# A change to a kernel

A Trainium2 kernel in raw Bass. Each change is traced through the code before it is run; then its result is given, and at the end why.

## The inputs

From the reference program:

~~~python
D_MODEL = 1024
BATCH = 1
SEQ = 256
DEPTH = 2
N_HEADS = 16
HEAD_DIM = D_MODEL // N_HEADS
N_MIXERS = 2
DILATED_GROUPS = ((128, 1), (512, 4), (2048, 16))
N_DIL_GROUPS = len(DILATED_GROUPS)
N_KV_HEADS = 4
Q_PER_KV = N_HEADS // N_KV_HEADS
Q_BLOCK = 128
GRID_W = 64
ROPE_THETA = 10000.0
D_FF = (7 * D_MODEL) // 2
N_EXPERTS = 8
TOP_K = 2
N_MOD = 6
EPS = 1e-6
NEG_INF = -1e30
kernel_name = 'hybrid_dilated_axial_moe_encoder'
_drawn_inputs = setup_inputs
def setup_inputs(seed: int = 0) -> dict:
    key = jax.random.key(seed)
    ks = jax.random.split(key, 18)
    f32 = jnp.float32
    D = D_MODEL
    def nrm(k, shape, fan_in):
        return jax.random.normal(k, shape, f32) * (fan_in ** -0.5)
    return {
        'x': jax.random.normal(ks[0], (BATCH, SEQ, D), f32),
        'c': jax.random.normal(ks[1], (BATCH, D), f32),
        'mod_w': nrm(ks[2], (DEPTH, D, N_MOD * D), D),
        'mod_b': 0.02 * jax.random.normal(ks[3], (DEPTH, N_MOD * D), f32),
        'norm_g': 1.0 + 0.02 * jax.random.normal(ks[4], (DEPTH, 4, D), f32),
        'l0_w_in': nrm(ks[5], (D, N_DIL_GROUPS * 3 * D), D),
        'l0_w_out': nrm(ks[6], (D, D), D),
        'l0_ffn_w_gate': nrm(ks[7], (D, D_FF), D),
        'l0_ffn_w_up': nrm(ks[8], (D, D_FF), D),
        'l0_ffn_w_down': nrm(ks[9], (D_FF, D), D_FF),
        'l1_w_in': nrm(ks[10], (D, D + 2 * N_KV_HEADS * HEAD_DIM), D),
        'l1_q_norm_g': 1.0 + 0.02 * jax.random.normal(ks[11], (HEAD_DIM,), f32),
        'l1_k_norm_g': 1.0 + 0.02 * jax.random.normal(ks[12], (HEAD_DIM,), f32),
        'l1_w_out': nrm(ks[13], (D, D), D),
        'l1_router_w': nrm(ks[14], (D, N_EXPERTS), D),
        'l1_exp_w_gate': nrm(ks[15], (N_EXPERTS, D, D_FF), D),
        'l1_exp_w_up': nrm(ks[16], (N_EXPERTS, D, D_FF), D),
        'l1_exp_w_down': nrm(ks[17], (N_EXPERTS, D_FF, D), D_FF),
    }
def setup_inputs(seed=0):
    import zlib
    import numpy as np
    out = dict(_drawn_inputs(seed))
    spreads = {}
    factors = {'l1_q_norm_g': 3.654, 'l1_k_norm_g': 3.653}
    for name, (base, spread) in spreads.items():
        noise = np.random.default_rng([zlib.crc32(name.encode()), seed]).standard_normal(out[name].shape)
        drawn = base * np.exp(spread * noise) if base else spread * noise
        out[name] = __import__('jax').numpy.asarray(drawn.astype(out[name].dtype))
    for name, factor in factors.items():
        out[name] = (out[name] * factor).astype(out[name].dtype)
    return out
~~~

## The kernel

This version passes the check below. Parts that the changes do not touch are left out, as marked.

~~~python
from contextlib import ExitStack
import numpy as np
import concourse.bass as bass
from concourse import mybir
F32 = mybir.dt.float32
F32R = mybir.dt.float32r
BF16 = mybir.dt.bfloat16
I32 = mybir.dt.int32
ALU = mybir.AluOpType
ACT = mybir.ActivationFunctionType
AX = mybir.AxisListType.X
DGE_RING = 3072
# ... lines 13 to 19 left out
P = 128
D = 1024
T = 256
NT = T // P
KC = D // P
# ... lines 25 to 31 left out
NE = 8
# ... lines 33 to 35 left out
EPS = 1e-6
BIG = 1e30
BANK = 512
RAW = 6
FIRST = 10
SPL = 3
MRAW = 4
TILE = 2048
M_QKV = 0
N_QKV_HALF = NG * 3 * 2
M_WO0 = M_QKV + 2 * N_QKV_HALF
M_FFN = M_WO0 + 4
NHALF = FF // 256
M_IN1 = M_FFN + 3 * NHALF
N_IN1 = 6
V_FFN = 6
M_WO1 = M_IN1 + N_IN1
# ... lines 53 to 106 left out
    for tt in range(NT):
# ... lines 108 to 124 left out
def build(nc, dram, out):
    ctx = ExitStack()
    with ctx:
        def sb(name, shape, dt=F32):
            return ctx.enter_context(nc.sbuf_tensor(name, shape, dt))
        def sem(name):
            return ctx.enter_context(nc.semaphore(name))
# ... lines 132 to 137 left out
        xo = sb("xo", [P, NT, D])
# ... lines 139 to 147 left out
        acol = sb("acol", [P, 4, KC])
        gcol = sb("gcol", [P, 4, KC])
        ss = sb("ss", [P, 8, NT])
        rms = sb("rms", [P, 8, NT])
        rstd = sb("rstd", [P, 8, NT])
# ... lines 153 to 156 left out
        ht = arena[:, 0:KC * T].rearrange("p (k t) -> p k t", k=KC)
# ... lines 158 to 175 left out
        hhi = sb("hhi", [P, BANK], F32R)
        hlo = sb("hlo", [P, BANK], F32R)
# ... lines 178 to 185 left out
        hhb = sb("hhb", [P, 4, P], F32R)
# ... lines 187 to 195 left out
        rt = arena[:, 8960:9600]
        rw = sb("rw", [P, KC, NE])
# ... lines 198 to 203 stand in the diff
        den = sb("den", [P, 32])
        rden = sb("rden", [P, 32])
        R = {name: 16 * n for n, name in enumerate((
            "L", "eq", "cand", "oh1", "l2", "oh2", "mask", "gate", "rank", "tmp", "tmp2", "gt2", "pair"))}
# ... lines 208 to 223 left out
        ps = ctx.enter_context(nc.psum_tensor("ps", [P, 8 * BANK], F32))
        def bank(b, a=0, z=BANK):
            return ps[:, b * BANK + a:b * BANK + z]
# ... lines 227 to 230 left out
        zeroed = sem("zeroed")
# ... lines 232 to 241 left out
        mcol_done = sem("mcol_done")
        turned = sem("turned")
        cols = sem("cols")
        c_act = sem("c_act")
        sq_done = sem("sq_done")
        rs_done = sem("rs_done")
        sqrt_done = sem("sqrt_done")
        hroot = sem("hroot")
        acol_done = sem("acol_done")
        xn_done = sem("xn_done")
        xT_done = sem("xT_done")
        ht_done = sem("ht_done")
        htv_done = sem("htv_done")
# ... lines 255 to 262 left out
        x_new = sem("x_new")
# ... lines 264 to 312 left out
        def shift_of(k):
            return mcol[:, (k // 2) * 6 + (k % 2) * 3, :]
# ... lines 315 to 320 left out
            return vcol[:, at:at + KC]
        first_slots = [raw[SPL + i // 2][:, i % 2 * D:i % 2 * D + D] for i in range(2 * SPL)] + [m[:, :] for m in mraw]
# ... lines 323 to 329 stand in the diff
        @block.sync
        def _(sp):
# ... lines 332 to 340 left out
            def qkv_group(half, g, rr, tiles=range(6)):
                for n in range(3):
                    for c in range(2):
                        if n * 2 + c not in tiles:
                            continue
                        fetch(M_QKV + n * 2 + c, rr, columns(w_in, half * 512 + g * 3 * D + n * D + c * 256),
# ... lines 347 to 440 left out
            for c in range(4):
                sp.wait_ge(x_new, 7 + c // 2)
# ... lines 443 to 447 left out
        def _(pool):
            def fetch_vector(layer, v):
                for kc in range(KC):
                    waits(pool, mod_used, 48 * layer + 8 * v + kc - MRAW + 1)
                    src = dram["mod_w"][layer, kc * P:(kc + 1) * P, bass.ds(v * D, D)]
# ... lines 453 to 463 left out
        def _(act):
            def high(s, rr=0):
                act.wait_ge(landed[s % RAW], 16 * (s // RAW + 1) + 16 * rr)
                waits(act, hi_used, s - SPL + 1 + 6 * rr)
                waits(act, lo_done, s - SPL + 1 + 6 * rr)
                act.activation(whi[s % SPL][:, :], raw[s % RAW][:, :], ACT.Copy).then_inc(hi_done, 1)
            def squares(c, srcs, wait_for=None):
                act.activation(warm[:, :], ones[:, 0:1], ACT.Sqrt)
# ... lines 472 to 492 stand in the diff
                            act.wait_ge(htv_done, 2 * k + q - 1)
                        act.activation(ahi[:, 2 * q:2 * q + 2, :], ht[:, 2 * q:2 * q + 2, :],
                                       ACT.Copy).then_inc(ahi_done, 1)
            def gate_row(k):
                act.wait_ge(gbp_done, k + 1)
                act.activation(gb[:, :], ps[:, 4 * BANK:6 * BANK], ACT.Copy).then_inc(gb_done, 1)
# ... lines 499 to 504 left out
                act.dma_start(gq[:, n, :], dram[name].rearrange("(a d) -> a d", a=1).broadcast_to([P, DH]))\
                   .then_inc(setup, 16)
# ... lines 507 to 512 stand in the diff
            high(0)
            modulated(0)
            for s in range(1, SPL):
                high(s)
# ... lines 517 to 519 left out
            for half in range(2):
                for k in range(N_QKV_HALF):
# ... lines 522 to 524 left out
                    if n == 0:
                        ins = act.activation(QT[:, g, 2 * c:2 * c + 2, :], src, ACT.Copy, scale=float(DH) ** -0.5)
# ... lines 527 to 532 left out
                    high(k + SPL, 3 * half)
# ... lines 534 to 536 left out
                for t in range(12):
                    if t < 8:
                        act.wait_ge(nm_done, 8 * half + t + 1)
                        for r in range(2):
                            ins = act.activation(SB[t % 3][:, r, :], SB[t % 3][:, r, :], ACT.Exp,
                                                 bias=nm[:, 2 * t + r:2 * t + r + 1],
                                                 accum_out=den[:, 2 * t + r:2 * t + r + 1])
                        ins.then_inc(e_done, 1)
                    if 2 <= t <= 9:
                        u = t - 2
                        act.wait_ge(pt_done, 8 * half + u + 1)
                        act.activation(PT[:, u % 2, :, :].rearrange("p r k -> p (r k)"), ps[:, 4 * BANK:6 * BANK],
                                       ACT.Copy).then_inc(pte_a, 1)
                    if t >= 5 and t % 2:
                        jp = (t - 5) // 2
                        act.wait_ge(pv_done, 8 * half + 2 * jp + 2)
                        act.activation(oT[:, bass.ds(half * 4 + jp, 1), :].rearrange("p a t -> p (a t)"),
                                       bank(6 + jp % 2, 0, T), ACT.Copy).then_inc(o_done, 1)
            def mixer_out(at, m, sub, pairs):
                for q in range(2, 4):
                    turned_high(q, pairs - 6 + 2 * q)
                for j in range(3):
# ... lines 559 to 565 stand in the diff
            def before_channel(sub):
                squares(2 + 2 * sub, [xs[:, tt, :] for tt in range(NT)], [(x_new, 2 * sub + tt + 1) for tt in range(NT)])
# ... lines 568 to 573 stand in the diff
                act.activation(sgl, bank(4), ACT.Silu).then_inc(silu_done, 1)
            def hidden_high(f):
# ... lines 576 to 581 left out
            def dense_step(f, s, rr):
                dense_high(f - 1, s + 6 * rr)
                silu(f, s + 1 + 6 * rr)
                high(s + SPL, rr)
                high(s + 1 + SPL, rr)
                high(s + 2 + SPL, rr)
            silu(0, M_FFN + 1)
            high(M_FFN + SPL)
            high(M_FFN + 1 + SPL)
            with act.Fori(0, (NHALF - 2) // 4) as i:
                for k in range(4):
                    dense_step(4 * i + k + 1, M_FFN + 2 + 3 * k, 2 * i)
            dense_step(NHALF - 1, M_FFN + 3 * NHALF - 4, 0)
# ... lines 595 to 603 stand in the diff
                    if k:
                        act.wait_ge(rope, 2 + (k - 1) * ROPE_TILE)
                    act.activation(t2[:, 0].rearrange("p t h d -> p (t h d)"), bank(k % 2), ACT.Square)
                act.activation(qkv[:, :, k * 256:k * 256 + 256], bank(k % 2).rearrange("p (t c) -> p t c", t=NT),
                               ACT.Copy).then_inc(in1_evac, 1)
                high(M_IN1 + k + SPL)
                if k < 5:
                    act.wait_ge(rope, 3 + k * ROPE_TILE)
                    act.activation(hs1[:, 0, k], hs1[:, 1, k], ACT.Sqrt).then_inc(hroot, 1)
            for q in range(6):
                act.wait_ge(pt_done, 16 + q + 1)
                src = bank(4 + q % 2)
                if q < 4:
                    ins = act.activation(QT1[:, 2 * q:2 * q + 2, :], src, ACT.Copy, scale=float(DH) ** -0.5)
# ... lines 618 to 620 left out
            for t in range(20):
                if t < 16:
                    u = t
                    act.wait_ge(nm_done, 16 + u + 1)
                    for r in range(2):
                        ins = act.activation(P1[:, u % 3, r * T:r * T + T], bank(2 * (u % 2) + r, 0, T), ACT.Exp,
                                             bias=nm[:, 2 * u + r:2 * u + r + 1],
# ... lines 628 to 631 left out
                if t >= 5 and t % 2:
                    i = (t - 5) // 2
                    act.wait_ge(pv_done, 16 + 2 * i + 2)
                    act.activation(oT[:, i, :], bank(6 + i % 2, 0, T), ACT.Copy).then_inc(o_done, 1)
# ... lines 636 to 641 stand in the diff
                act.wait_ge(gath, unit)
                waits(act, glo_done, earlier)
                for kc in range(KC):
                    ins = act.activation(dst[:, kc, :], ps[:, b * BANK + kc * n:b * BANK + (kc + 1) * n], ACT.Identity,
                                         bias=shift_of(3)[:, kc:kc + 1], scale=acol[:, 3, kc:kc + 1])
# ... lines 647 to 661 left out
            def step(q, i, before, rr=0, tiles=6, aside=None, early=None, left=None):
                s, kind = tile_of(q, i), PASSES[q]
                high(s + SPL, rr)
                if left is not None:
                    act.wait_ge(w_used, s)
                    act.activation(ye, ps[:, 0:2 * BANK], ACT.Copy).then_inc(ye_done, 1)
# ... lines 668 to 694 left out
            def expert_pass(q, p=0, final=False):
# ... lines 696 to 709 left out
                act.activation(ye, ps[:, 0:2 * BANK], ACT.Copy).then_inc(ye_done, 1)
# ... lines 711 to 723 left out
            act.activation(ye, ps[:, 0:2 * BANK], ACT.Copy).then_inc(ye_done, 1)
# ... lines 725 to 732 left out
        def _(pe):
# ... lines 734 to 758 left out
            def columns_by_tokens(b, s, rr=0, stage=None):
                ready(s, rr)
                for c in range(2):
                    for kc in range(KC):
                        if stage is not None and c == 0 and kc % 2 == 0:
                            pe.wait_ge(alo_done, 4 * stage + kc // 2 + 1)
# ... lines 765 to 784 stand in the diff
                for kc in range(KC):
                    ins = pe.matmul(bank(b, kc, kc + 1), acc[:, kc * P:(kc + 1) * P], ones[:, 0:1], start=True, stop=True)
                ins.then_inc(colsum, 1)
            def spread_gate(sub):
                pe.wait_ge(dg_done, sub + 1)
                for kc in range(KC):
                    ins = pe.matmul(ps[:, 4 * BANK + kc * P:4 * BANK + (kc + 1) * P], ones, dg[:, kc * P:(kc + 1) * P],
                                    start=True, stop=True)
                ins.then_inc(gbp_done, 1)
            def idle_products(b, events, n=4):
                for s, value in events:
                    pe.wait_ge(s, value)
                    for _ in range(n):
                        pe.matmul(bank(b), zb[:, :], zb[:, :].unsqueeze(1).broadcast_to([P, BANK // P, P]),
                                  start=True, stop=True, skip_group_check=True)
            def through_boundary(sub):
# ... lines 801 to 814 stand in the diff
            def out_part(k, m, sub, j, tt):
                if tt == 0:
                    pe.wait_ge(alo_done, 4 * k + j + 1)
                    ready(m + j)
                    if j == 3:
                        spread_gate(sub)
                for n in range(2):
                    for kk in range(2):
                        kc = 2 * j + kk
                        ins = products(bank(2 * tt + n), act_T(kc, tt * P, tt * P + P),
                                       weights(m + j, kk * D + n * BANK, kk * D + n * BANK + BANK),
# ... lines 826 to 830 left out
            def mixer_out(k, m, sub, done):
                for part in range(done, 4 * NT):
                    out_part(k, m, sub, part // NT, part % NT)
# ... lines 834 to 854 left out
            for half in range(2):
# ... lines 856 to 880 left out
                for t in range(11):
# ... lines 882 to 898 left out
                    if t >= 3:
# ... lines 900 to 903 left out
                        if u == 2:
                            pe.wait_ge(mcol_done, 2 * half + 4)
                        for c, (kt, g) in enumerate(((0, 0), (1, 0), (tt, 1), (tt, 2))):
                            for r in range(2):
                                j = 2 * jp + r
                                ins = pe.matmul(ps[64 * r:64 * r + DH, (6 + jp % 2) * BANK + tt * P:
                                                   (6 + jp % 2) * BANK + tt * P + P],
                                                V0[:, kt, g, j * DH:j * DH + DH], PT[:, u % 2, r, c * P:c * P + P],
                                                start=(c == 0), stop=(c == 3))
                        ins.then_inc(pv_done, 1)
                    if t == 8:
# ... lines 915 to 921 stand in the diff
            def hidden_T(f):
                pe.wait_ge(h_ready, f + 1)
# ... lines 924 to 926 left out
            def down_tile(f, s, rr, last=False):
                pe.wait_ge(hlo_done, f + 1)
                ready(s, rr)
                for tt in range(NT):
                    for n in range(2):
                        for k in range(2):
                            fc = 2 * k + tt
                            ins = products(bank(2 * tt + n), (hhi[:, fc * P:fc * P + P], hlo[:, fc * P:fc * P + P]),
                                           weights(s, k * D + n * BANK, k * D + n * BANK + BANK), False, last and k == 1,
# ... lines 936 to 939 left out
            def dense_step(f, s, rr, V=None):
# ... lines 941 to 943 left out
                columns_by_tokens(5, s + 1, rr)
                down_tile(f - 1, s + 2, rr)
# ... lines 946 to 953 stand in the diff
                for k in range(4):
                    dense_step(4 * i + k + 1, M_FFN + 2 + 3 * k, 2 * i, V_FFN + 2 * i + k // 2 if k % 2 else None)
            dense_step(NHALF - 1, M_FFN + 3 * NHALF - 4, 0)
            pe.wait_ge(h_ready, NHALF)
# ... lines 958 to 965 stand in the diff
                tokens_by_columns(k % 2, M_IN1 + k, 0, 3 if k == 0 else None)
            idle_products(6, [(rope, ROPE_END - n) for n in (9, 7, 5, 3, 1)], 3)
# ... lines 968 to 977 left out
            def scores(u):
# ... lines 979 to 983 left out
                for r in range(2):
                    ins = pe.matmul(bank(2 * (u % 2) + r, 0, T), QT1[64 * r:64 * r + 64, i, tt * P:tt * P + P],
# ... lines 986 to 988 left out
            for t in range(19):
# ... lines 990 to 999 left out
                if t >= 16:
                    out_part(4, M_WO1, 2, (t - 16) // NT, (t - 16) % NT)
                if t < 15:
                    scores(t + 1)
                if t >= 3:
# ... lines 1005 to 1008 left out
                    for r in range(2):
                        for tk in range(NT):
                            at = D + NKV * DH + i // 2 * DH
                            ins = pe.matmul(ps[64 * r:64 * r + DH, (6 + i % 2) * BANK + tt * P:
                                               (6 + i % 2) * BANK + tt * P + P],
# ... lines 1014 to 1016 left out
            mixer_out(4, M_WO1, 2, 3)
            through_boundary(2)
# ... lines 1019 to 1030 stand in the diff
            pe.wait_ge(route, R_CHOSEN)
            mask = [rt[:, R["mask"] + tt * NE:R["mask"] + tt * NE + NE] for tt in range(NT)]
            for at, first, second in ((0, ones, ones), (NE, upper, None), (2 * NE, ones, upper)):
                pe.matmul(bank(5, at, at + NE), first, mask[0], start=True, stop=second is None)
                if second is not None:
                    ins = pe.matmul(bank(5, at, at + NE), second, mask[1], start=False, stop=True)
            ins.then_inc(counted, 1)
            def gather_block(sel, n, b):
                for kc in range(KC):
                    for tt in range(NT):
                        ins = pe.matmul(ps[:, b * BANK + kc * n:b * BANK + (kc + 1) * n], xo[:, tt, kc * P:(kc + 1) * P],
# ... lines 1042 to 1063 left out
            def expert_tiles(q, ba, bb, s, rr, between=None):
                for k in range(2):
                    if k and between:
                        between()
                    high, low = [], []
# ... lines 1069 to 1086 left out
            def downs(q, i, s, rr, after=None):
# ... lines 1088 to 1092 left out
                if wide:
                    pe.wait_ge(gb_copied, steps_b(*after) + 1)
                    pe.wait_ge(ub_copied, steps_b(*after) + 1)
                for k in range(2):
                    high, low = [], []
# ... lines 1098 to 1209 left out
        def _(dve):
            def low(s, rr=0):
                dve.wait_ge(hi_done, s + 1 + 6 * rr)
                waits(dve, w_used, s - SPL + 1 + 6 * rr)
                dve.tensor_tensor(wlo[s % SPL][:, :], raw[s % RAW][:, :], whi[s % SPL][:, :].bitcast(F32),
                                  ALU.subtract).then_inc(lo_done, 1)
            def mod_tile(V, kc):
# ... lines 1217 to 1224 left out
                if kc == 0:
                    waits(dve, colsum, V)
                    dve.tensor_scalar(acc[:, :], src, c, None, ALU.mult).then_inc(mod_used, 1)
                else:
                    dve.wait_ge(mod_used, 8 * V + kc)
                    dve.scalar_tensor_tensor(acc[:, :], src, c, acc[:, :], ALU.mult, ALU.add).then_inc(mod_used, 1)
            def mod_store(V, b=7):
# ... lines 1232 to 1250 stand in the diff
                dve.wait_ge(acol_done, k + 1)
                for q in (2, 3):
                    dve.wait_ge(xT_done, 4 * k + q + 1)
                    for j in range(2):
                        kc = 2 * q + j
                        ins = dve.tensor_scalar(ht[:, kc, :], bank(turned_bank(k, q), j * T, j * T + T),
                                                acol[:, k, kc:kc + 1], shift_of(k)[:, kc:kc + 1], ALU.mult, ALU.add)
                    ins.then_inc(htv_done, 1)
            def low_stationary(k):
                for q in range(4):
                    dve.wait_ge(ahi_done, 4 * k + q + 1)
                    dve.tensor_tensor(alo[:, 2 * q:2 * q + 2, :], ht[:, 2 * q:2 * q + 2, :],
                                      ahi[:, 2 * q:2 * q + 2, :].bitcast(F32), ALU.subtract).then_inc(alo_done, 1)
            def diagonals(sub):
                dve.wait_ge(mcol_done, sub // 2 * 6 + sub % 2 * 3 + 3)
                dve.tensor_tensor(gcol[:, sub, :], gate_of(sub), norm_of(sub, 1), ALU.mult).then_inc(gcol_done, 1)
                dve.wait_ge(gcol_done, sub + 1)
                for kc in range(KC):
# ... lines 1269 to 1283 stand in the diff
                mod_tile(0, kc)
            dve.wait_ge(turned, 1)
            dve.tensor_copy(vcol[:, 0:64], bank(4, 0, 64))
            dve.tensor_copy(bcol[:, :], bank(4, 128, 224)).then_inc(cols, 1)
            dve.wait_ge(cols, 1)
            mod_store(0)
            for kc in range(KC):
# ... lines 1291 to 1293 left out
                if kc == 3:
                    low(0)
            mod_store(1)
            modulation(0)
            modulated(0)
            low_stationary(0)
            for s in range(1, SPL):
                low(s)
# ... lines 1302 to 1305 left out
            for half in range(2):
# ... lines 1307 to 1315 left out
                dve.tensor_scalar(cst[:, C_DIST:NCONST], cst[:, C_DIST:NCONST], 1.0 / 16, None,
                                  ALU.mult).then_inc(dist_ok, 1)
# ... lines 1318 to 1321 left out
                for t in range(9):
                    if t < 8:
# ... lines 1324 to 1328 left out
                        for r in range(2):
                            dve.scalar_tensor_tensor(SB[u % 3][:, r, :], cst[:, at:at + SEEN], -slope(2 * jp + r),
                                                     bank(2 * (u % 2) + r), ALU.mult, ALU.add).then_inc(sb_done, 1)
# ... lines 1332 to 1335 left out
                    if t >= 1:
                        u = t - 1
                        dve.wait_ge(e_done, 8 * half + u + 1)
                        dve.reciprocal(rden[:, 2 * u:2 * u + 2], den[:, 2 * u:2 * u + 2]).then_inc(rd_done, 1)
                        dve.wait_ge(rd_done, 8 * half + u + 1)
                        for r in range(2):
                            ins = dve.tensor_scalar(SB[u % 3][:, r, :], SB[u % 3][:, r, :],
                                                    rden[:, 2 * u + r:2 * u + r + 1], None, ALU.mult)
                        ins.then_inc(pn_done, 1)
            def mixer_out(k, m, c, sub):
                for q in range(2, 4):
                    turned_low(k, q)
                diagonals(sub)
# ... lines 1349 to 1361 stand in the diff
                dve.wait_ge(w_used, used)
                dve.tensor_tensor(hsb, sgl, bank(5), ALU.mult).then_inc(h_ready, 1)
# ... lines 1364 to 1366 left out
            def dense_step(f, s, rr, V=None, between=()):
                low(s + SPL, rr)
# ... lines 1369 to 1373 left out
                low(s + 1 + SPL, rr)
                for k in between[2:4]:
                    mod_tile(V, k)
                low(s + 2 + SPL, rr)
                for k in between[4:]:
                    mod_tile(V, k)
            low(M_FFN + SPL)
            hidden(0, M_FFN + 2)
            low(M_FFN + 1 + SPL)
            with dve.Fori(0, (NHALF - 2) // 4) as i:
                for k in range(4):
                    V = V_FFN + 2 * i + k // 2
                    dense_step(4 * i + k + 1, M_FFN + 2 + 3 * k, 2 * i, V, range(6, KC) if k % 2 else range(6))
                    if k % 2:
# ... lines 1388 to 1400 stand in the diff
                ins.then_inc(rope, 1)
                dve.wait_ge(rope, step[0])
            for tt in range(NT):
                for n in range(2):
# ... lines 1405 to 1407 left out
                    dve.tensor_tensor(cg[:, tt, n, :], gq[:, n, :], cst[:, C_COS + tt * DH:C_COS + tt * DH + DH], ALU.mult)
                    for c in range(2):
                        ins = dve.tensor_tensor(so[:, :, c, :], g[:, :, 1 - c, :], sn[:, :, c, :], ALU.mult)
            chain(ins)
            for k in range(N_IN1):
                if k < 5:
# ... lines 1414 to 1416 left out
                    chain(dve.tensor_reduce(hs1[:, 2, k], t2[:, 0], AX, ALU.add))
                    chain(dve.tensor_scalar(hs1[:, 1, k], hs1[:, 2, k], 1.0 / DH, EPS, ALU.mult, ALU.add))
                low(M_IN1 + k + SPL)
                if k < 5:
                    dve.wait_ge(hroot, k + 1)
                    chain(dve.reciprocal(hs1[:, 2, k], hs1[:, 0, k]))
# ... lines 1423 to 1434 left out
                    else:
                        dst = t1[:, :, D:D + 2 * NKV * DH].rearrange("p t (h c d) -> p t h c d", h=NKV, c=2)
                        for c in range(2):
                            ins = dve.tensor_tensor(dst[:, :, :, c, :], qk, t2[:, 1], ALU.add)
                        chain(ins)
            assert step[0] == ROPE_END, step
            for t in range(19):
                if t < 16:
                    u = t
                    dve.wait_ge(s_done, 16 + u + 1)
                    src = ps[:, 2 * (u % 2) * BANK:2 * (u % 2) * BANK + 2 * BANK].rearrange("p (r c) -> p r c", r=2)
                    dve.tensor_reduce(nm[:, 2 * u:2 * u + 2], src[:, :, 0:T], AX, ALU.max, negate=True).then_inc(nm_done, 1)
                if 1 <= t <= 16:
                    u = t - 1
                    dve.wait_ge(e_done, 16 + u + 1)
                    dve.reciprocal(rden[:, 2 * u:2 * u + 2], den[:, 2 * u:2 * u + 2]).then_inc(rd_done, 1)
                    dve.wait_ge(rd_done, 16 + u + 1)
                    for r in range(2):
                        pr = P1[:, u % 3, r * T:r * T + T]
                        ins = dve.tensor_scalar(pr, pr, rden[:, 2 * u + r:2 * u + r + 1], None, ALU.mult)
                    ins.then_inc(pn_done, 1)
                if 2 <= t <= 17:
                    u = t - 2
                    dve.wait_ge(pt_done, 22 + u + 1)
# ... lines 1459 to 1469 stand in the diff
                    ins = dve.tensor_scalar(Selb[:, tt, :], iota[:, 0:HP], v[tt], None, ALU.is_equal)
                ins.then_inc(sel_done, 1)
            made = [0]
            def routing(ins):
                made[0] += 1
                ins.then_inc(route, 1)
                dve.wait_ge(route, made[0])
            def r3(name):
                return rt[:, R[name]:R[name] + 16].rearrange("p (t e) -> p t e", t=NT)
            def per_tile(at):
                return rt[:, at:at + 2]
            def spread(v):
                return v.unsqueeze(2).broadcast_to([P, NT, NE])
            def over_tiles(v):
# ... lines 1484 to 1490 stand in the diff
                routing(dve.tensor_tensor(r3("cand"), r3("eq"), over_tiles(desc), ALU.mult))
                routing(dve.tensor_reduce(per_tile(fx), r3("cand"), AX, ALU.max))
                routing(dve.tensor_tensor(r3(oh), over_tiles(desc), spread(per_tile(fx)), ALU.is_equal))
                if oh == "oh1":
                    routing(dve.scalar_tensor_tensor(rt[:, R["l2"]:R["l2"] + 16], rt[:, R["oh1"]:R["oh1"] + 16], -BIG,
                                                     rt[:, R["L"]:R["L"] + 16], ALU.mult, ALU.add))
            routing(dve.tensor_tensor(r3("mask"), r3("oh1"), r3("oh2"), ALU.add))
# ... lines 1498 to 1500 left out
            dve.wait_ge(counted, 1)
            routing(dve.scalar_tensor_tensor(rt[:, R["rank"]:R["rank"] + 16], bank(5, NE, 3 * NE), 1.0,
                                             rt[:, R["mask"]:R["mask"] + 16], ALU.add, ALU.mult))
            routing(dve.tensor_scalar(rt[:, R["rank"]:R["rank"] + 16], rt[:, R["rank"]:R["rank"] + 16], -1.0, None, ALU.add))
            slots([rt[:, R["rank"] + tt * NE:R["rank"] + tt * NE + 1] for tt in range(NT)])
            dve.tensor_tensor(fold, ident[:, 0:HP], ident[:, HP:P], ALU.add).then_inc(fold_done, 1)
            experts = cst[:, C_EI:C_EI + NE]
            order = cst[:, C_ORDER:C_ORDER + NE]
            def by_place(v):
                return v.unsqueeze(1).broadcast_to([P, NE, NE])
            def square(v):
                return v.rearrange("p (a e) -> p a e", a=NE)
            def tiled(v, n=NE):
                return v.rearrange("p (t q) -> p t q", t=NT)
            def routing_gates():
                dve.wait_ge(e_gate, 1)
                routing(dve.tensor_scalar(per_tile(R_G2), per_tile(R_E), 1.0, None, ALU.add))
                routing(dve.reciprocal(per_tile(R_G1), per_tile(R_G2)))
                routing(dve.tensor_tensor(per_tile(R_G2), per_tile(R_E), per_tile(R_G1), ALU.mult))
                routing(dve.tensor_tensor(r3("gate"), r3("oh1"), spread(per_tile(R_G1)), ALU.mult))
                routing(dve.tensor_tensor(r3("gt2"), r3("oh2"), spread(per_tile(R_G2)), ALU.mult))
                routing(dve.tensor_tensor(r3("gate"), r3("gate"), r3("gt2"), ALU.add))
            def routing_order():
                routing(dve.scalar_tensor_tensor(key, bank(5, 0, NE), float(NE), desc, ALU.mult, ALU.add))
                routing(dve.memset(key[:, 0:1], -1.0))
                routing(dve.tensor_tensor(square(above), by_place(key),
                                          key.unsqueeze(2).broadcast_to([P, NE, NE]), ALU.is_gt))
                routing(dve.tensor_reduce(place, square(above), AX, ALU.add))
# ... lines 1529 to 1532 left out
                dve.tensor_copy(ids[0:1, 0:NE], idf[0:1, 0:NE]).then_inc(routed, 1)
# ... lines 1534 to 1558 left out
            def routing_extra():
# ... lines 1560 to 1570 left out
                dve.tensor_copy(ids[0:1, NE:LOOPS + 1], idf[0:1, NE:LOOPS + 1]).then_inc(routed, 1)
# ... lines 1572 to 1584 left out
            def add_scattered(q, tt, b, p=0):
                u = q - 2 + p
                dve.wait_ge(y_add, 1 + 4 * u + 2 * tt)
                for n in range(2):
                    dve.wait_ge(scat, 4 * u + 2 * tt + n + 1)
                    part_y = yacc[:, tt, n * BANK:n * BANK + BANK]
                    dve.tensor_tensor(part_y, part_y, bank(b + n), ALU.add).then_inc(y_add, 1)
# ... lines 1592 to 1652 left out
            def step(q, i, before, p=0, tiles=6, aside=None, post=None):
                s, kind, rr = tile_of(q, i), PASSES[q], NF * p
                if before is not None and has_b(PASSES[before[0]]):
# ... lines 1656 to 1658 left out
                    dve.tensor_tensor(sb_h.rearrange("p f t -> p (f t)"), sb_s, bank(7, 4 * HP, 8 * HP),
                                      ALU.mult).then_inc(hb_done, 1)
# ... lines 1661 to 1748 left out
~~~

## The check

Each version is built for the chip and then run in the instruction-level simulator with its race detector on. The run must end, and the outputs must be finite and agree with the reference within bounds. A version can fail by a data race, a semaphore race, a deadlock, NaN or inf, wrong values, a read of memory that it has not written, or a refusal by the build. The simulator fills memory that was never written with NaN and refuses most reads of bytes that still belong to an earlier tile.

## Change 1, to the kernel above

~~~diff
--- before.py
+++ after.py
@@ -198,6 +198,7 @@
         tab = sb("tab", [P, NEXTRA + 3, 4])
         cur = sb("cur", [P, 8])
         warm = sb("warm", [P, 1])
+        eps = sb("eps", [P, 1])
         idf = sb("idf", [P, 16])
         ids = sb("ids", [1, 16], I32)
         nm = sb("nm", [P, 32])
@@ -323,7 +324,7 @@
         def first_at(m):
             return m if m < FIRST else m - FIRST
         def turned_bank(k, q):
-            return q if k == 0 and q >= 2 else 4 + q % 2
+            return q if k == 0 and q >= 2 else 4 + q
         def waits(eng, s, value):
             if not isinstance(value, int) or value > 0:
                 eng.wait_ge(s, value)
@@ -472,21 +473,22 @@
                 for tt in range(NT):
                     if wait_for:
                         act.wait_ge(*wait_for[tt])
-                    act.activation(xo[:, tt, :], srcs[tt], ACT.Square,
+                    act.activation(xo[:, tt, :], srcs[tt], ACT.Square, scale=float(D) ** -0.5,
                                    accum_out=ss[:, c, tt:tt + 1]).then_inc(sq_done, 1)
-                act.wait_ge(rs_done, 2 * c + 1)
-                act.activation(rstd[:, c, :], rms[:, c, :], ACT.Sqrt).then_inc(sqrt_done, 1)
+                    act.wait_ge(sq_done, 2 * c + tt + 1)
+                    act.activation(rms[:, c, tt:tt + 1], ss[:, c, tt:tt + 1], ACT.Sqrt,
+                                   bias=eps[:, 0:1]).then_inc(sqrt_done, 1)
             def modulated(k, split=True):
                 act.wait_ge(acol_done, k + 1)
-                for q in range(2):
-                    act.wait_ge(xT_done, 4 * k + q + 1)
-                    for j in range(2):
-                        kc = 2 * q + j
-                        ins = act.activation(ht[:, kc, :], bank(turned_bank(k, q), j * T, j * T + T), ACT.Identity,
-                                             bias=shift_of(k)[:, kc:kc + 1], scale=acol[:, k, kc:kc + 1])
-                    ins.then_inc(ht_done, 1)
-                if split:
-                    for q in range(4):
+                for q in range(4):
+                    if q < 2:
+                        act.wait_ge(xT_done, 4 * k + q + 1)
+                        for j in range(2):
+                            kc = 2 * q + j
+                            ins = act.activation(ht[:, kc, :], bank(turned_bank(k, q), j * T, j * T + T), ACT.Identity,
+                                                 bias=shift_of(k)[:, kc:kc + 1], scale=acol[:, k, kc:kc + 1])
+                        ins.then_inc(ht_done, 1)
+                    if split:
                         if q < 2:
                             act.wait_ge(ht_done, 2 * k + q + 1)
                         else:
@@ -507,6 +509,7 @@
             act.dma_start(rw[:, :, :], dram["l1_router_w"].rearrange("(k p) e -> p k e", p=P)).then_inc(setup, 16)
             act.wait_ge(c_landed, 16)
             act.activation(ccol[:, :], vcol[:, 64:72], ACT.Silu).then_inc(c_act, 1)
+            act.wait_ge(zeroed, 1)
             act.wait_ge(setup, SETUP)
             act.wait_ge(x_landed, TOKENS)
             squares(0, [xs[:, tt, :] for tt in range(NT)])
@@ -559,7 +562,6 @@
                     high(m + j + SPL)
                 gate_row(sub)
                 squares_out(1 + 4 * (sub // 2), sub, m + 4)
-                high(m + 3 + SPL)
             def squares_out(c, sub, used):
                 squares(c, [ps[:, 2 * tt * BANK:2 * (tt + 1) * BANK] for tt in range(NT)],
                         [(first_out, sub + 1), (w_used, used)])
@@ -568,6 +570,7 @@
             mixer_out(1, M_WO0, 0, 8)
             before_channel(0)
             modulated(1)
+            high(M_WO0 + 3 + SPL)
             def silu(f, used):
                 act.wait_ge(w_used, used)
                 waits(act, h_ready, f)
@@ -595,9 +598,9 @@
             dense_high(NHALF - 1, M_IN1 - 1)
             gate_row(1)
             squares_out(3, 1, M_IN1)
-            high(M_IN1 - 1 + SPL)
             before_channel(1)
             modulated(2)
+            high(M_IN1 - 1 + SPL)
             for k in range(N_IN1):
                 act.wait_ge(w_used, M_IN1 + k + 1)
                 if k < 5:
@@ -636,6 +639,7 @@
             mixer_out(4, M_WO1, 2, 16)
             before_channel(2)
             modulated(3, split=False)
+            high(M_WO1 + 3 + SPL)
             act.wait_ge(route, R_DIFF)
             act.activation(rt[:, R_E:R_E + 2], rt[:, R_D:R_D + 2], ACT.Exp).then_inc(e_gate, 1)
             def evacuate_gather(dst, hi, n, b, unit, earlier):
@@ -765,20 +769,16 @@
                         ins = products(bank(b, c * T, c * T + T), weights(s, kc * 256 + c * P, kc * 256 + c * P + P),
                                        act_T(kc, 0, T), kc == 0, kc == KC - 1, c == 1 and kc == KC - 1, True)
                 ins.then_inc(w_used, 1)
-            def transpose_stream(k, src_ready, after=None):
-                src_ready()
-                for q in range(4):
-                    if q >= 2:
-                        if k:
-                            pe.wait_ge(ht_done, 2 * k + q - 1)
-                        if after:
-                            after(q - 2)
-                    for j in range(2):
-                        for tt in range(NT):
+            def transpose_stream(k, src_ready):
+                for tt in range(NT):
+                    src_ready(tt)
+                    for q in range(4):
+                        for j in range(2):
                             kc = 2 * q + j
                             ins = pe.transpose(bank(turned_bank(k, q), (2 * j + tt) * P, (2 * j + tt + 1) * P),
                                                xo[:, tt, kc * P:(kc + 1) * P], ident)
-                    ins.then_inc(xT_done, 1)
+                        if tt == NT - 1:
+                            ins.then_inc(xT_done, 1)
             def column_sums(V, b=7):
                 pe.wait_ge(mod_used, 8 * V + 8)
                 waits(pe, mcol_done, V)
@@ -801,14 +801,14 @@
                 c = 2 * sub + 1
                 idle_products(6, ((sq_done, 2 * c + 1), (sq_done, 2 * c + 2), (rs_done, 2 * c + 2),
                                   (post_t, 2 * sub + 1), (post_t, 2 * sub + 2), (x_new, 2 * sub + 1),
-                                  (x_new, 2 * sub + 2), (sq_done, 2 * c + 4), (rs_done, 2 * c + 4)))
+                                  (x_new, 2 * sub + 2), (sq_done, 2 * c + 3)))
             pe.wait_ge(zeroed, 1)
             pe.wait_ge(vectors, VECTORS)
             pe.transpose(bank(4, 0, 64), rows[0:64, 0, :], ident[0:64, 0:64])
             pe.transpose(bank(4, 128, 224), rows[0:96, 1, :], ident[0:96, 0:96]).then_inc(turned, 1)
             idle_products(6, [(mod_used, n) for n in range(4, KC)], 3)
             column_sums(0)
-            transpose_stream(0, lambda: (pe.wait_ge(xn_done, 2), pe.wait_ge(cols, 1)))
+            transpose_stream(0, lambda tt: (pe.wait_ge(xn_done, tt + 1), pe.wait_ge(cols, 1)))
             idle_products(6, [(mod_used, n) for n in range(KC + 3, 2 * KC)], 5)
             column_sums(1)
             idle_products(6, ((colsum, 2), (mcol_done, 2), (acol_done, 1), (ht_done, 1)), 5)
@@ -915,7 +915,7 @@
                         ahead[half][0]()
             mixer_out(1, M_WO0, 0, 3)
             through_boundary(0)
-            transpose_stream(1, lambda: pe.wait_ge(xn_done, 4))
+            transpose_stream(1, lambda tt: pe.wait_ge(xn_done, 3 + tt))
             def open_banks(n):
                 for b in range(n):
                     pe.matmul(bank(b), zb[:, :], zb[:, :].unsqueeze(1).broadcast_to([P, BANK // P, P]), start=True, stop=False, skip_group_check=True)
@@ -946,8 +946,6 @@
                 if V is not None:
                     column_sums(V)
             open_banks(4)
-            idle_products(6, ((htv_done, 3),))
-            pe.wait_ge(htv_done, 4)
             columns_by_tokens(4, M_FFN, 0, 2)
             columns_by_tokens(5, M_FFN + 1)
             with pe.Fori(0, (NHALF - 2) // 4) as i:
@@ -958,8 +956,8 @@
             spread_gate(1)
             down_tile(NHALF - 1, M_IN1 - 1, 0, last=True)
             through_boundary(1)
-            transpose_stream(2, lambda: pe.wait_ge(xn_done, 6))
-            idle_products(6, ((htv_done, 5), (htv_done, 6)))
+            pe.wait_ge(mcol_done, 12)
+            transpose_stream(2, lambda tt: pe.wait_ge(xn_done, 5 + tt))
             for k in range(N_IN1):
                 if k >= 2:
                     pe.wait_ge(in1_evac, k - 1)
@@ -1019,12 +1017,16 @@
             def logits_part(q):
                 for kc in (2 * q, 2 * q + 1):
                     for tt in range(NT):
-                        ins = pe.matmul(bank(6 + tt, 0, NE), ht[:, kc, tt * P:tt * P + P], rw[:, kc, :],
+                        ins = pe.matmul(bank(2 + tt, 0, NE), ht[:, kc, tt * P:tt * P + P], rw[:, kc, :],
                                         start=(kc == 0), stop=(kc == KC - 1))
                 return ins
-            transpose_stream(3, lambda: pe.wait_ge(xn_done, 8), logits_part)
+            transpose_stream(3, lambda tt: pe.wait_ge(xn_done, 7 + tt))
+            pe.wait_ge(ht_done, 7)
+            logits_part(0)
             pe.wait_ge(htv_done, 7)
             logits_part(2)
+            pe.wait_ge(ht_done, 8)
+            logits_part(1)
             pe.wait_ge(htv_done, 8)
             logits_part(3).then_inc(logits, 1)
             idle_products(1, [(route, n) for n in (1, 3, 5, 7, 9, 11)], 3)
@@ -1232,19 +1234,17 @@
                 dve.wait_ge(colsum, V + 1)
                 dve.tensor_tensor(mcol[:, bass.ds(V, 1), :].rearrange("p a k -> p (a k)"), bank(b, 0, KC),
                                   bcol[:, bass.ds(V * KC, KC)], ALU.add).then_inc(mcol_done, 1)
-            def root(c):
-                dve.wait_ge(sq_done, 2 * (c + 1))
-                dve.tensor_scalar(rms[:, c, :], ss[:, c, :], 1.0 / D, EPS, ALU.mult, ALU.add).then_inc(rs_done, 1)
-                dve.wait_ge(sqrt_done, c + 1)
-                dve.reciprocal(rstd[:, c, :], rstd[:, c, :]).then_inc(rs_done, 1)
-                dve.wait_ge(rs_done, 2 * c + 2)
+            def root(c, tt):
+                dve.wait_ge(sqrt_done, 2 * c + tt + 1)
+                dve.reciprocal(rstd[:, c, tt:tt + 1], rms[:, c, tt:tt + 1]).then_inc(rs_done, 1)
+                dve.wait_ge(rs_done, 2 * c + tt + 1)
             def modulation(k):
                 dve.wait_ge(mcol_done, k // 2 * 6 + k % 2 * 3 + 2)
                 dve.scalar_tensor_tensor(acol[:, k, :], scale_of(k), 1.0, norm_of(k, 0), ALU.add,
                                          ALU.mult).then_inc(acol_done, 1)
             def normalise(c, n):
-                root(c)
                 for tt in range(NT):
+                    root(c, tt)
                     dve.tensor_scalar(xo[:, tt, :], xs[:, tt, :], rstd[:, c, tt:tt + 1], None,
                                       ALU.mult).then_inc(xn_done, 1)
             def modulated(k):
@@ -1269,15 +1269,15 @@
                     ins = dve.tensor_scalar(dg[:, kc * P:(kc + 1) * P], ident, gcol[:, sub, kc:kc + 1], None, ALU.mult)
                 ins.then_inc(dg_done, 1)
             def residual(c, sub, ys):
-                root(c)
                 dve.wait_ge(gb_done, sub + 1)
                 for tt in range(NT):
+                    root(c, tt)
                     dve.scalar_tensor_tensor(xo[:, tt, :], ys[tt], rstd[:, c, tt:tt + 1], gb[:, :], ALU.mult,
                                              ALU.mult).then_inc(post_t, 1)
-                for tt in range(NT):
                     dve.wait_ge(post_t, 2 * sub + tt + 1)
                     dve.tensor_tensor(xs[:, tt, :], xs[:, tt, :], xo[:, tt, :], ALU.add).then_inc(x_new, 1)
             y_banks = [ps[:, 2 * tt * BANK:2 * (tt + 1) * BANK] for tt in range(NT)]
+            dve.memset(eps[:, :], EPS)
             dve.memset(zb[:, :], 0.0).then_inc(zeroed, 1)
             dve.wait_ge(c_act, 1)
             for kc in range(KC):
@@ -1349,13 +1349,12 @@
                 for j in range(3):
                     low(m + j + SPL)
                 residual(c, sub, y_banks)
+            modulation(1)
             mixer_out(1, M_WO0, 1, 0)
-            modulation(1)
-            dve.wait_ge(x_new, 2)
             normalise(2, 1)
-            low(M_WO0 + 3 + SPL)
             modulated(1)
             low_stationary(2)
+            low(M_WO0 + 3 + SPL)
             diagonals(1)
             def hidden(f, used):
                 dve.wait_ge(silu_done, f + 1)
@@ -1388,13 +1387,12 @@
                         mod_store(V)
             dense_step(NHALF - 1, M_FFN + 3 * NHALF - 4, 0)
             hidden_low(NHALF - 1, hsb)
+            modulation(2)
             residual(3, 1, y_banks)
-            modulation(2)
-            dve.wait_ge(x_new, 4)
             normalise(4, 2)
-            low(M_IN1 - 1 + SPL)
             modulated(2)
             low_stationary(3)
+            low(M_IN1 - 1 + SPL)
             step = [0]
             def chain(ins):
                 step[0] += 1
@@ -1459,11 +1457,9 @@
                     dve.tensor_copy(PT1[:, u % 2, :], bank(4 + u % 2)).then_inc(pte_v, 1)
                 if t in (15, 16):
                     turned_low(4, t - 15)
+            modulation(3)
             mixer_out(4, M_WO1, 5, 2)
-            modulation(3)
-            dve.wait_ge(x_new, 6)
             normalise(6, 3)
-            low(M_WO1 + 3 + SPL)
             modulated(3)
             def slots(v):
                 for tt in range(NT):
@@ -1484,7 +1480,7 @@
                 return v.unsqueeze(1).broadcast_to([P, NT, NE])
             desc = cst[:, C_DESC:C_DESC + NE]
             dve.wait_ge(logits, 1)
-            routing(dve.tensor_copy(r3("L"), ps[:, 6 * BANK:8 * BANK].rearrange("p (t c) -> p t c", t=NT)[:, :, 0:NE]))
+            routing(dve.tensor_copy(r3("L"), ps[:, 2 * BANK:4 * BANK].rearrange("p (t c) -> p t c", t=NT)[:, :, 0:NE]))
             for src, mx, fx, oh in (("L", R_M1, R_F, "oh1"), ("l2", R_M2, R_F2, "oh2")):
                 routing(dve.tensor_reduce(per_tile(mx), r3(src), AX, ALU.max))
                 routing(dve.tensor_tensor(r3("eq"), r3(src), spread(per_tile(mx)), ALU.is_equal))
~~~

### Trace

1. Hunks in diff order.
 - Adds SBUF `eps` [P,1].
 - `turned_bank` for k≥1 becomes banks 4,5,6,7; k=0 stays 4,5,2,3.
 - `squares`: Square with scale, then Sqrt per `tt` with bias `eps`, into `rms`; `sq_done`, `sqrt_done`.
 - ACT `modulated`: the split is interleaved per q.
 - ACT waits `zeroed` before `squares(0)`.
 - ACT `high(m + 3 + SPL)` leaves `mixer_out` and follows `modulated(1)`; `high(M_IN1 - 1 + SPL)` follows `modulated(2)`; `high(M_WO1 + 3 + SPL)` follows `modulated(3)`.
 - PE `transpose_stream`: tt outermost, no `after`.
 - `through_boundary`: the last waits become `(sq_done, 2c+3)`.
 - PE streams 0 to 3 wait on `xn_done` per tt; `htv_done` waits are removed; `mcol_done` 12 is added.
 - Logits move from banks 6,7 to 2,3, with new waits.
 - DVE `root` per tt, with `normalise` and `residual` interleaved; `eps` memset.
 - DVE `modulation` moves before each boundary, `x_new` waits go, and two of the `low` calls move.
 - The `r3("L")` copy reads banks 2,3.

2. `eps`. Is it written before the Sqrt reads it? `dve.memset(eps[:, :], EPS)` precedes the `zb` memset that increments `zeroed`. The Trainium skill's TensorE page calls the Vector queue strict FIFO, and the increment sits on the later engine instruction. ACT waits `zeroed` 1. Four bytes per partition do not matter for space.

3. Arithmetic of the root. The scale 1024^-0.5 = 1/32 gives sum(x²/1024); Sqrt adds `eps` through its bias, a legal [P,1] SBUF pointer, and DVE takes the reciprocal. This equals the old 1/sqrt(mean + EPS). The Sqrt reads `ss` only after `act.wait_ge(sq_done, 2 * c + tt + 1)`, which closes the read-after-write on one engine.

4. Counts. `sqrt_done` is now 2 per c; `root(c, tt)` waits 2c+tt+1: c=0 waits 1 and 2, c=3 waits 7 and 8, c=7 waits 15 and 16. `rs_done` is still 2 per c, so the idle wait `(rs_done, 2 * c + 2)` is reachable. `(sq_done, 2c+3)` is the first Square of the following norm: 5 for sub 0, reachable from `x_new` 1.

5. `xo`. Could DVE write `xo[:, 0]` while ACT still squares into it? In `residual`, tt=0 waits for the Sqrt of tt=0, and the Square precedes it. ACT then squares tile 1 into `xo[:, 1]`, a disjoint slice. `before_channel` squares into `xo[:, tt]` only after `x_new` 2·sub+tt+1, the add that reads it. `normalise` waits the following Sqrt. The removed `x_new` 2, 4 and 6 waits are implied by that chain: `x_new`, then Square, then Sqrt, then DVE. Closed.

6. Stream k=1. At tt=0, q=0..3, j=0,1, slices 0 and 2 of banks 4..7 are filled; at tt=1, slices 1 and 3, with `xT_done` 5,6,7,8. ACT reads bank 4 after 5, while PE writes bank 5. Were banks 6 and 7 free? Their last readers are the ACT `oT` copies, and `mixer_out` on PE waits `alo_done`, which descends from them. Bank 7's `mod_store` reads were covered by `pe.wait_ge(mcol_done, 2 * half + 4)`, 6 for half 1. Banks 4,5 were read by `gate_row`; `residual` waits `gb_done` before `xn_done`.

7. After stream 1 the waits `htv_done` 3 and 4 are gone. `columns_by_tokens(4, M_FFN, 0, 2)` waits `alo_done` 9 before it writes bank 4, which implies the q=0 activations. It has waited for `alo_done` 12 by the end of c=0, so bank 5 and later bank 7 are released too.

8. Stream 2. Bank 7 holds column sums for V = 6..11. With FF = 3584, NHALF = 14, the loop makes 3 trips, and the last `mod_store(11)` gives `mcol_done` 12, exactly the added wait. It is issued before the last DVE `dense_step`, so no cycle. Products for k=0,1 go to banks 0,1, whose readers finished before `x_new` 4.

9. Stream 3 and logits. Parts run 0,2,1,3; kc=0 has start and kc=7 has stop, both in the right places. The waits are `ht_done` 7, `htv_done` 7, `ht_done` 8, `htv_done` 8, matching increments 2k+1 and 2k+2 for k=3. Banks 2,3 were last read by the residual, before `xn_done` 7. The copy reads banks 2,3 at stride BANK. Consistent.

10. Moved `modulation(k)`: it needs `mcol_done` 5, 8 and 11 for k=1,2,3. All are stored before those points: 6, then 12 twice.

11. Tile splits, first boundary. ACT `high(M_WO0+6)` = M_FFN+2 comes after `modulated(1)`; DVE `low(M_WO0 + 3 + SPL)` comes after `low_stationary(2)`. PE first needs M_FFN and M_FFN+1, produced by the j=1,2 calls. No cycle.

12. Second boundary. The last `dense_step` has s = M_IN1-4, giving tiles M_IN1-1, M_IN1 and M_IN1+1. The moved pair is M_IN1+2, on both ACT and DVE. Present on both sides.

13. Third boundary. ACT gains `high(M_WO1 + 3 + SPL)` after `modulated(3)`. On DVE the hunk deletes `low(M_WO1 + 3 + SPL)` between `normalise(6, 3)` and `modulated(3)`. Is it put back? The hunk is 11 lines to 9, with one addition (`modulation(3)`) and three deletions; the last hunk starts at 1484 → 1480, so nothing is inserted between. No later hunk exists. The `low` of tile M_WO1+6 is simply gone.

14. Could an unseen line perform it? Unprinted lines are unchanged, and in the passing version the tile was split exactly at the deleted line; a second `low` elsewhere would have put `lo_done` one ahead. `low` is what increments `lo_done`, one per tile in tile order.

15. Consequence. After the j loop `lo_done` = M_WO1+6. The next `low` is M_WO1+7, which brings it to M_WO1+7 instead of M_WO1+8. From here every count is one short. `high(s)` waits `lo_done` s-SPL+1; for s = M_WO1+9 that is M_WO1+7, met one tile late. These waits become stricter, so no new race appears. PE reaching M_WO1+6 would use the residue in `wlo` left from tile M_WO1+3: finite but wrong products.

16. Does it then end? The body of `ready` is left out; it must wait for the low part of tile s, hence `lo_done` s+1. For middle tiles the next tile's `low`, issued with lookahead SPL = 3, supplies the count. For the last tile L no later `low` exists: the total is L, the wait asks L+1, and PE stops. ACT and DVE then wait for `w_used` and the final Square, and SP for `x_new` 7. An earlier stop is possible where a left-out wait has less slack.

17. Weighing. The norm, bank and logits changes all close. The missing `low` is certain on every schedule: it makes one tile wrong and leaves a semaphore one short for good. The permanent shortage prevents completion, so a hang should be met before outputs are compared. The remaining doubt is the unprinted body of `ready` and the expert tail, which could make it wrong values. Forecast: deadlock.

Verdict before the run: it deadlocks (chance of passing: 3 in 100).

### Result

The version deadlocked.

~~~text
DeadlockException: Deadlock detected!
simulate(): machine quiescent with 15 timeline(s) still parked — deadlock:
  The program has branches, so an instruction said to be still to come may never run.
  Core 0: PE is stuck at I-14880 (Matmult, kernel.py:1062): lo_done (Sem112) is 427 and must be >= 428. Everything found on this core that adds to it has run; DVE I-18028 (TensorTensor, kernel.py:1216) is the last in program order.
  Core 0: PL is stuck at I-18080 (EventSemaphore): barrier_Pool_Activation_PE_DVE_SP_gather (Sem96) is 0 and must be >= 4. SP I-18077 (Drain, just after kernel.py:446) would add 1, but comes 17 instructions after I-1971, where SP is stuck; 3 more instructions would add to it.
  Core 0: DVE is stuck at I-18039 (TensorTensor, kernel.py:1587): scat (Sem188) is 24 and must be >= 25. PE I-14
~~~

## Trying a fix

Steps 13 to 16 found this: DVE never runs `low(M_WO1 + 3 + SPL)`. PE needs `lo_done` 428, but all of `low`'s increments, through I-18028, give 427, one short. DVE's wait for `scat` 25 over 24 likely follows from PE's stop.

~~~diff
--- before.py
+++ after.py
@@ -1462,4 +1462,5 @@
             normalise(6, 3)
             modulated(3)
+            low(M_WO1 + 3 + SPL)
             def slots(v):
                 for tt in range(NT):
~~~

The call supplies the missing increment and writes the low part of tile M_WO1 + 6. It stands after `modulated(3)`, as the matching `high` does on ACT, and at the other two boundaries DVE also splits after `modulated`. Its `hi_done` and `w_used` waits need nothing that DVE produces later. The remaining risk is a race or a wrong value in the unprinted expert tail that the hang hid. Chance of passing: 88 in 100.

The patched version passed the check.

The run confirms that the one call ends the hang and that outputs and races pass the check; the patched version was not run on a chip. The patch cures the fault and keeps every hunk of the change, though no hunk was tested alone. DVE now waits for the matching `high` before routing. By the code, the deleted line's old place, before `modulated(3)`, would likely do too (not run).

## Why change 1 failed

The rule comes from the code: one `low` per `high`, in tile order, since PE's waits count tiles. Before the change `mixer_out` on ACT split tile 94, and DVE's `low` between `normalise(6, 3)` and `modulated(3)` matched it. Later calls only lend their counts to the tile before. A chip would hang as well (not run), because no instruction is left to make the increment.

The trace in hindsight. Steps 13 to 16 decided it: the deleted `low`, the count one short for good, and the last tile asking L+1.

Step 16 is false in part: "ACT and DVE then wait for `w_used` and the final Square". DVE is parked on `scat`; the printed message does not name ACT's wait. The other numbers recounted hold: banks 4 to 7, `mcol_done` 12, and tiles M_WO1+6 and M_WO1+7, which are 94 and 95.

Step 4's c=7 and step 16's body of `ready` rested on left-out lines. The result bears out that PE waits for one `lo_done` more than the calls supply, and that no earlier wait stopped it for good. The patched version passes, so the norm, bank and logits changes pass the check too.

To carry over. When paired calls on two engines are moved across a boundary, list every call with its tile number on both engines, and check that the producer of a cumulative semaphore still runs once per tile; with lookahead, a missing call may surface only at the last tile.
